# A change to a kernel

A Trainium2 kernel in raw Bass. Each change is traced through the code before it is run; then its result is given, and at the end why.

## The inputs

From the reference program:

~~~python
D_MODEL = 1024
BATCH = 1
SEQ = 256
DEPTH = 1
D_MIX = D_MODEL
HEAD_DIM = 64
SB_HEADS = 8
SB_WIDTH = SB_HEADS * HEAD_DIM
SG_HEADS = 8
SG_WIDTH = SG_HEADS * HEAD_DIM
D_IN = 3 * SB_WIDTH + 2 * SG_WIDTH
CHUNK = 128
Q_BLOCK = 128
N_GROUPS = 4
EXPERTS_PER_GROUP = 8
TOP_K = 2
D_EXPERT = 512
EPS = 1e-6
DA_HEADS = 4
DA_DIM = 64
NSA_HEADS = 8
NSA_GROUPS = 2
NSA_DIM = 64
NSA_CMP_BLOCK = 32
NSA_SEL_BLOCK = 64
NSA_TOPN = 16
NSA_WINDOW = 512
NSA_CMP_HIDDEN = 256
MEM_LEN = 256
CA_HEADS = 4
CA_DIM = 128
PEER_HEADS = 8
PEER_NKEYS = 128
PEER_EXPERTS = PEER_NKEYS * PEER_NKEYS
PEER_DKEY = 256
PEER_TOPK = 16
PEER_CHUNK = 128
DA_QK = DA_HEADS * 2 * DA_DIM
DA_V = DA_HEADS * 2 * DA_DIM
NSA_Q = NSA_HEADS * NSA_DIM
NSA_KV = 6 * NSA_GROUPS * NSA_DIM
NSA_G = NSA_HEADS * 3
IN_SIZES = (DA_QK, DA_QK, DA_V, NSA_Q, NSA_KV, NSA_G, D_MODEL, D_MODEL)
IN_TOTAL = DA_QK * 2 + DA_V + NSA_Q + NSA_KV + NSA_G + 2 * D_MODEL
_drawn_inputs = setup_inputs
def setup_inputs(seed=0):
    out = dict(first_inputs(seed))
    for name, value in second_inputs(seed + 1).items():
        if name != "x":
            out[name + "_2"] = value
    return out
def setup_inputs(seed=0):
    import zlib
    import numpy as np
    out = dict(_drawn_inputs(seed))
    spreads = {}
    factors = {'sg_norm_g': 4.612,
     'b_spatial': 3.265,
     'sb_out_norm_g': 3.105,
     'sg_out_norm_g': 3.976,
     'ffn_norm_g': 2.678,
     'b_router_group': 4.22,
     'b_router_expert': 4.327,
     'norm_mix_2': 4.17,
     'diff_subln_2': 5.756,
     'nsa_cmp_pos_2': 3.514,
     'nsa_ck_w1_2': 2.689,
     'nsa_ck_w2_2': 2.679,
     'norm_cross_2': 8.0,
     'norm_mem_2': 8.0,
     'norm_ffn_2': 45.961,
     'norm_final_2': 8.027}
    for name, (base, spread) in spreads.items():
        noise = np.random.default_rng([zlib.crc32(name.encode()), seed]).standard_normal(out[name].shape)
        drawn = base * np.exp(spread * noise) if base else spread * noise
        out[name] = __import__('jax').numpy.asarray(drawn.astype(out[name].dtype))
    for name, factor in factors.items():
        out[name] = (out[name] * factor).astype(out[name].dtype)
    return out
~~~

## The kernel

This version passes the check below. Parts that the changes do not touch are left out, as marked.

~~~python
from contextlib import ExitStack
import concourse.bass as bass
from concourse import mybir
F32 = mybir.dt.float32
F32R = mybir.dt.float32r
U32 = mybir.dt.uint32
ALU = mybir.AluOpType
ACT = mybir.ActivationFunctionType
AX = mybir.AxisListType.X
EPS = 1e-6
SLOTS = 64
LOWS_BEFORE_SUB = 45
TURN, TAKE = 50, 52
D = 1024
NC_CONST = dict(ident=128, tri=128, neg=128, m01=128, negu=128, neg1=128, one=128, dist=384, cmpb=128, cmpv=16,
# ... lines 16 to 19 left out
class Steps:
    def __init__(self, sem, names):
        self.sem, self.names, self.count = sem, list(names), 0
        self.value = {n: i + 1 for i, n in enumerate(self.names)}
        assert len(self.value) == len(self.names)
    def up(self, name):
        assert self.names[self.count] == name, (self.names[self.count], name)
        self.count += 1
        return self.sem, 1
    def at(self, name):
        return self.sem, self.value[name]
    def end(self):
        return self.sem, len(self.names)
class Own:
    def __init__(self, sem):
        self.sem, self.count = sem, 0
    def up(self):
        self.count += 1
        return self.sem, 1
    def at(self):
        return self.sem, self.count
class Bump:
    def __init__(self, t, lo, hi):
        self.t, self.at, self.hi = t, lo, hi
# ... lines 44 to 46 left out
        assert self.at <= self.hi, (self.at, self.hi)
        return a.rearrange(s, **kw) if s else a
def split_steps(u):
    return [f"{u}.{k}" for k in range(4)]
def program(nc, x, const, small, rows, w_in, w_sp, w_out, w_r, w_gate, w_up, w_down, mem, w_in2, ck1, ck2,
            w_a, w_b, w_out2, w_cq, w_ckv, w_co, w_pq, subk, peer_u, peer_v, fin2, out):
    with ExitStack() as ctx:
        place = {}
        def sb(name, shape, dt=F32):
            t = ctx.enter_context(nc.sbuf_tensor(name, shape, dt))
            place[name] = nc.sbuf_base - 4 * shape[1]
            return t
        def rounded(name, over, at, n):
            return nc.alloc_sbuf_tensor_at(name, [128, n], F32R, offset=place[over] + 4 * at)
        def sem(name):
            return ctx.enter_context(nc.semaphore(name))
        AR = sb("AR", [128, 8 * 4096])
        Wk = sb("Wk", [128, 9216])
        Hs = sb("Hs", [128, 2 * D])
        XSs = sb("XSs", [128, 2 * D])
        NTs = sb("NTs", [128, 8 * 256])
        CO = sb("CO", [128, sum(NC_CONST.values())])
# ... lines 69 to 74 stand in the diff
        def parts(t, widths):
            at, d = 0, {}
            for k, n in widths.items():
                d[k] = t[:, at:at + n]
                at += n
            return d
        co, sm, rw = parts(CO, NC_CONST), parts(SM, NC_SMALL), parts(RW, NC_ROWS)
        ident = co["ident"]
        H = Hs[:, :].rearrange("p (t d) -> p t d", t=2)
        XS = XSs[:, :].rearrange("p (t d) -> p t d", t=2)
        XZ = AR[:, 7 * 4096:7 * 4096 + 2048].rearrange("p (t d) -> p t d", t=2)
        NT = NTs[:, :].rearrange("p (c t) -> p c t", c=8)
        WR = Wk[:, 8900:9188].rearrange("p (c n) -> p c n", c=8)
        HI = [rounded(f"HI{i}", "AR", (4 + i) * 4096, 4096) for i in range(2)]
        LO = [rounded(f"LO{i}", "AR", i * 4096, 4096) for i in range(4)]
        XHt, XLt = rounded("XH", "XSs", 0, 2048), rounded("XL", "NTs", 0, 2048)
        X2 = tuple(v[:, :].rearrange("p (c t) -> p c t", c=8) for v in (XHt, XLt))
        def P(b, n=1):
            return PSt[:, b * 512:(b + n) * 512]
        def bc(ap, shape):
            return ap.broadcast_to(shape)
        def rows8(w):
# ... lines 97 to 100 left out
        ring = [sem(f"ring{i}") for i in range(7)]
# ... lines 102 to 104 left out
        for n, (name, src) in enumerate((("in0", w_in[0]), ("in1", w_in[1]), ("in2", w_in[2]), ("in4", w_in[4]),
# ... lines 106 to 111 left out
        for n, (name, src, half) in enumerate((
# ... lines 113 to 121 left out
        def raw(name):
            s = loads[name][1]
            return AR[:, s * 4096:s * 4096 + 4096] if s < 6 else Wk[:, 4800:8896]
        def load_piece(sp, name, behind=2):
# ... lines 126 to 128 left out
            src, dst = loads[name][0], raw(name)
            to = dst.rearrange("p (a n) -> p a n", a=src.shape[1]) if len(src.shape) == 3 else dst
# ... lines 131 to 137 left out
        def low_quarters(eng, name, highs, steps, quarters=range(4)):
            w, hi, lo = raw(name), HI[loads[name][2]][:, :], LO[loads[name][1]][:, :]
            for k in quarters:
                cs = slice(1024 * k, 1024 * k + 1024)
                eng.wait_ge(*highs.at(f"{name}.{k}"))
                eng.tensor_tensor(lo[:, cs], w[:, cs], hi[:, cs].bitcast(F32), ALU.subtract).then_inc(*steps.up(f"{name}.{k}"))
        def mm(pe, o, l, r, start, stop):
            return pe.matmul(o, l, r, start=start, stop=stop, skip_group_check=True)
# ... lines 146 to 186 left out
        def turn_act(act, X, gain, steps, tag, turned, name):
            for c in range(8):
                if c % 2 == 0:
                    act.wait_ge(*turned.at(f"{name}.{c // 2}"))
                act.activation(X[0][:, c, :], chunk(c), ACT.Copy, scale=1.0 if gain is None else gain[:, c:c + 1]).then_inc(
                    *steps.up(f"{tag}{c}"))
        def turn_dve(dve, X, gain, highs, steps, tag):
            for c in range(8):
                if c % 2 == 0:
                    dve.wait_ge(*highs.at(f"{tag}{c + 1}"))
                dve.scalar_tensor_tensor(X[1][:, c, :], chunk(c), 1.0 if gain is None else gain[:, c:c + 1],
                                         X[0][:, c, :].bitcast(F32), ALU.mult, ALU.subtract).then_inc(*steps.up(f"{tag}{c}"))
        def mean(dve, ss, width):
            return dve.tensor_scalar(ss, ss, 1.0 / width, EPS, ALU.mult, ALU.add)
        def square_sum(act, src, junk, ss):
            return act.activation(junk, src, ACT.Square, accum_out=ss)
        def square_sum_dve(dve, src, junk, ss):
            return dve.tensor_tensor_reduce(junk, src, src, 1.0, 0.0, ALU.mult, ALU.add, ss)
        def scaled(dve, o, i, s):
            return dve.tensor_scalar(o, i, s, None, ALU.mult)
        own, a_own = Own(sem("dve_own")), Own(sem("act_own"))
# ... lines 208 to 210 left out
        ld_x, ld_id, ld_sm, ld_co, ld_rw, ld_wr, ld_ws = (sem(f"ld_{n}") for n in ("x", "id", "sm", "co", "rw", "wr", "ws"))
        a_pe = Steps(sem("a_pe"), [*split_steps("turn"), *fours("q"), *fours("k"), "z0", "z1", "z2", *twos("v"), *twos("g"), *twos("u"),
                                   "sum0", "sum1", "sum2", "space", "pv", *split_steps("turn2"), "r00", "r01", "r10", "r11"])
        a_act = Steps(sem("a_act"), ["sq", "root", "xs0", "in0.0", "in0.1", "in0.2", *eights("x"), "in0.3", *split_steps("in1"), *fours("q"),
# ... lines 215 to 217 left out
        a_dve = Steps(sem("a_dve"), ["ss", "mean", "rstd", "xs1", "in0.0", "in0.1", *eights("x"), "in0.2", "in0.3", *split_steps("in1"),
# ... lines 219 to 222 left out
        a_pool = Steps(sem("a_pool"), ["ws"])
        wk = Bump(Wk, 0, 9200)
        w2 = Bump(AR, 6 * 4096, 8 * 4096)
        aq, ak = (wk(1024, "p (m t) -> p m t", m=4) for _ in range(2))
# ... lines 227 to 234 left out
        def mixers_sp(sp):
            sp.dma_start(H, x.rearrange("(t p) d -> p t d", p=128)).then_inc(ld_x, 16)
            sp.dma_start(CO[:, 0:128], const[:, 0:128]).then_inc(ld_id, 16)
            sp.dma_start(SM[:, :], small).then_inc(ld_sm, 16)
            load_piece(sp, "in0")
            sp.dma_start(CO[:, 128:], const[:, 128:]).then_inc(ld_co, 16)
            sp.dma_start(RW[:, 0:1536], rows).then_inc(ld_rw, 16)
# ... lines 242 to 252 left out
        def mixers_pe(pe):
# ... lines 254 to 266 left out
            for b, (kt, qt) in enumerate(blocks):
# ... lines 268 to 376 left out
        def mixers_dve(dve):
# ... lines 378 to 393 left out
            for b, (kt, qt) in enumerate(blocks):
# ... lines 395 to 398 left out
                if kt == qt:
                    v = s.rearrange("p (h t) -> p h t", h=8)
                    dve.wait_ge(*a_dve.at(f"sp{b}"))
                    dve.tensor_tensor(v, v, bc(co["m01"].unsqueeze(1), [128, 8, 128]), ALU.mult).then_inc(*a_dve.up(f"sp{b}m"))
# ... lines 403 to 410 left out
            for tt in range(2):
                t = dve.scalar_tensor_tensor(VG[:, tt, :], VG[:, tt, :], ST[:, 4 + tt:5 + tt], rw["sg"], ALU.mult, ALU.mult)
            t.then_inc(*a_dve.up("vg"))
            for b in (0, 2):
                v, zv = (t.rearrange("p (h t) -> p h t", h=8) for t in (T1[:, b * 1024:(b + 1) * 1024], P(2 * b, 2)))
                dve.wait_ge(*a_pe.at(f"sum{b}"))
                dve.tensor_tensor(v, zv, bc(co["neg"].unsqueeze(1), [128, 8, 128]), ALU.min).then_inc(*a_dve.up(f"min{b}"))
            dve.wait_ge(*a_pe.at("space"))
            dve.wait_ge(*a_act.at("u1"))
            for c in range(2):
                o = P(6, 2).rearrange("p (h c d) -> p h c d", h=8, c=2)[:, :, c, :]
                v, u = (t[:, c, a:].rearrange("p (h d) -> p h d", h=8) for t, a in ((MX, 512), (U1, 0)))
                dve.tensor_tensor(v, o, bc(sm["bsp"].unsqueeze(2), [128, 8, 64]), ALU.add).then_inc(*a_dve.up(f"mx{c}"))
                dve.wait_ge(*a_dve.at(f"mx{c}"))
                dve.tensor_tensor(v, v, u, ALU.mult).then_inc(*a_dve.up(f"mx{c}u"))
# ... lines 426 to 441 left out
        def mixers_pool(pool):
            pool.wait_ge(ld_ws, 16)
            pool.wait_ge(ld_co, 16)
            pool.tensor_tensor(WS, WS, bc(co["tri"].unsqueeze(1), [128, 8, 128]), ALU.mult).then_inc(*a_pool.up("ws"))
# ... lines 446 to 463 left out
        m_pe, m_act, m_dve = Steps(sem("m_pe"), m_pe_names), Steps(sem("m_act"), m_act_names), Steps(sem("m_dve"), m_dve_names)
        m_pool = Steps(sem("m_pool"), ["xl"])
        f_pe, f_act, f_dve = sem("f_pe"), sem("f_act"), sem("f_dve")
        f_ld = [sem(f"f_ld{i}") for i in range(3)]
        wk = Bump(Wk, 0, 4800)
        w2 = Bump(AR, 6 * 4096, 8 * 4096)
        XGH = rounded("XGH", "AR", 6 * 4096 + 6144, 2048)
# ... lines 471 to 486 left out
        PG = rounded("PG", "Wk", wk.at, 1024)[:, :].rearrange("p (b t n) -> p b t n", b=2, t=2)
        wk(1024)
        HP = wk(512, "p (b n) -> p b n", b=2)
        PT2 = rounded("PT2", "Wk", wk.at, 512)[:, :].rearrange("p (b n) -> p b n", b=2)
        wk(512)
        YH = rounded("YH", "Wk", wk.at, 1024)[:, :].rearrange("p (b n) -> p b n", b=2)
# ... lines 493 to 496 left out
        YL = rounded("YL", "AR", w2.at, 1024)[:, :].rearrange("p (b n) -> p b n", b=2)
        io = co["iota"]
        def experts_sp(sp):
            sp.wait_ge(*a_pe.at("r11"))
            for ex in range(32):
                for k, name in enumerate((f"eg{ex}", f"eu{ex}", f"ed{ex}")):
# ... lines 503 to 632 left out
        def route_dve(dve):
            steps = {
# ... lines 635 to 640 left out
                "ghot": lambda tt: dve.tensor_scalar(OG[:, tt, :], io[:, 0:4], XF[:, 0, tt, 0:1], None, ALU.is_equal),
                "gneg": lambda tt: scaled(dve, sc[:, 0, tt:tt + 1], M8[:, 0, tt, 0:1], -1.0),
                "gone": lambda tt: dve.reciprocal(sc[:, 2, tt:tt + 1], sc[:, 1, tt:tt + 1]),
                "masked": lambda tt: dve.tensor_tensor(EX[:, tt, :].rearrange("p (g n) -> p g n", g=4),
                                                       LG[:, tt, 4:36].rearrange("p (g n) -> p g n", g=4),
                                                       bc(OG[:, tt, :].unsqueeze(2), [128, 4, 8]), ALU.mult),
# ... lines 647 to 652 left out
                "share": lambda tt: dve.tensor_scalar(M8[:, 0, tt, 0:2], M8[:, 0, tt, 0:2], sc[:, 5, tt:tt + 1], sc[:, 2, tt:tt + 1],
                                                      ALU.mult, ALU.mult),
                "hot0": lambda tt: dve.tensor_scalar(OE[:, 0, tt, :], io[:, 0:8], XF[:, 1, tt, 0:1], None, ALU.is_equal),
                "hot1": lambda tt: dve.tensor_scalar(OE[:, 1, tt, :], io[:, 0:8], XF[:, 1, tt, 1:2], None, ALU.is_equal),
                "hots": lambda tt: dve.tensor_tensor(EX[:, tt, 0:8], OE[:, 0, tt, :], OE[:, 1, tt, :], ALU.add),
                "chosen": lambda tt: dve.tensor_tensor(SL[:, tt, :].rearrange("p (g n) -> p g n", g=4),
                                                       bc(EX[:, tt, 0:8].unsqueeze(1), [128, 4, 8]),
                                                       bc(OG[:, tt, :].unsqueeze(2), [128, 4, 8]), ALU.mult),
# ... lines 661 to 663 left out
                "gates": lambda tt: dve.tensor_tensor(CB[:, tt, :].rearrange("p (g n) -> p g n", g=4),
                                                      bc(EX[:, tt, 0:8].unsqueeze(1), [128, 4, 8]),
                                                      bc(OG[:, tt, :].unsqueeze(2), [128, 4, 8]), ALU.mult),
            }
            order = [*first, *second, *third]
            for k, name in enumerate(order):
# ... lines 670 to 679 left out
        def places_dve(dve, g):
            b = g % 2
            slot = bc(io[:, 0:64].unsqueeze(1), [128, 4, 64])
            for tt in range(2):
                pg = PG[:, b, tt, :].rearrange("p (e s) -> p e s", e=4)
                dve.tensor_tensor(pg, slot, bc(RK[:, tt, 4 * g:4 * g + 4].unsqueeze(2), [128, 4, 64]), ALU.is_equal).then_inc(
# ... lines 686 to 692 left out
        def experts_dve(dve):
# ... lines 694 to 711 left out
            dve.scalar_tensor_tensor(rkf, slf, -1000.0, P(0)[:, 0:64], ALU.mult, ALU.add).then_inc(*m_dve.up("rank0"))
# ... lines 713 to 720 left out
            dve.tensor_tensor(crf, crf, cbf, ALU.mult).then_inc(*m_dve.up("rest1"))
# ... lines 722 to 724 left out
            for ex in range(32):
# ... lines 726 to 733 left out
                dve.tensor_tensor(HM[:, b, :], SG[:, b, :], P(4 + b)[:, 256:512], ALU.mult).then_inc(*m_dve.up(f"h{ex}"))
# ... lines 735 to 741 left out
                dve.scalar_tensor_tensor(YL[:, b, :], P(6), SLOT_GATE[:, b:b + 1], YH[:, b, :].bitcast(F32), ALU.mult,
                                         ALU.subtract).then_inc(*m_dve.up(f"ys{ex}"))
# ... lines 744 to 748 left out
        def experts_pool(pool):
            pool.wait_ge(*m_act.at("xh"))
            pool.wait_ge(*m_pe.at("turn3"))
            pool.tensor_tensor(XHt[:, :], XSs[:, :], XGH[:, :].bitcast(F32), ALU.subtract).then_inc(*m_pool.up("xl"))
# ... lines 753 to 756 left out
        rest_places = [AR[:, 2 * 4096:3 * 4096], AR[:, 3 * 4096:4 * 4096], Wk[:, 4800:8896]]
# ... lines 758 to 761 left out
        def rest_sp(sp):
            with overflowed(sp):
                sp.wait_ge(*m_pe.at("add31"))
                for ex in range(32):
                    for k, (src, c) in enumerate(((w_gate[ex], 8), (w_up[ex], 8), (w_down[ex], 4))):
# ... lines 767 to 807 left out
        def rest_dve(dve):
            with overflowed(dve):
                for ex in range(32):
                    for tt in range(2):
                        dve.wait_ge(f_act, 4 * ex + tt + 1)
                        dve.wait_ge(f_pe, 10 * ex + 2 * tt + 2)
                        dve.scalar_tensor_tensor(RHM[:, tt, :], RSG[:, tt, :], CR[:, tt, ex:ex + 1], P(5 + 2 * tt), ALU.mult,
                                                 ALU.mult).then_inc(f_dve, 1)
# ... lines 816 to 827 left out
        def first_end_dve(dve):
# ... lines 829 to 836 left out
            for tt in range(2):
                t = dve.scalar_tensor_tensor(H[:, tt, :], H[:, tt, :], ST[:, tt:tt + 1], rw["fin1"], ALU.mult, ALU.mult)
# ... lines 839 to 853 left out
        for n in range(27):
# ... lines 855 to 858 left out
            if m is not None:
# ... lines 860 to 864 left out
            if m is not None:
                b_pe_names.append(f"turn{m}")
                b_act_names.append(f"pt{m}")
            for half in range(2):
                if half:
                    m = weighted(n - 3)
                    if m is not None:
# ... lines 872 to 888 left out
        b_dve_names += [*branch(0, ("sa", "sb", "sx")), *split_steps("kv0"), *eights("m"), *branch(1, ("sa", "sb", "sx")),
                        *split_steps("o20")]
        b_pe, b_act, b_dve = Steps(sem("b_pe"), b_pe_names), Steps(sem("b_act"), b_act_names), Steps(sem("b_dve"), b_dve_names)
        b_pool = Steps(sem("b_pool"), ["kp"])
        ld_c2 = sem("ld_c2")
        wk = Bump(Wk, 0, 9200)
        w2 = Bump(AR, 6 * 4096, 8 * 4096)
        bq, bk, qB, kV = (wk(1024, "p (m t) -> p m t", m=4) for _ in range(4))
# ... lines 897 to 904 left out
        OA = w2(1024, "p (t n) -> p t n", t=2)
# ... lines 906 to 922 left out
        MM = RW[:, :].rearrange("p (t d) -> p t d", t=2)
        MX2 = tuple(rounded(n, "AR", at, 2048)[:, :].rearrange("p (c t) -> p c t", c=8)
                    for n, at in (("MH", 6 * 4096), ("ML", 6 * 4096 + 2048)))
        junk = AR[:, 6 * 4096:6 * 4096 + 2048].rearrange("p (t d) -> p t d", t=2)
        ld_mem = sem("ld_mem")
# ... lines 928 to 946 left out
        def mixers2_pe(pe):
# ... lines 948 to 967 left out
            def piece_pe(i):
# ... lines 969 to 995 left out
                elif i == 7:
                    pe.wait_ge(*b_act.at("vc"))
                    vcb = bc(VC.rearrange("p (g d) -> p g d", g=2).unsqueeze(2), [8, 2, 4, 64])
# ... lines 999 to 1032 left out
            for n in range(27):
                if n < 24:
                    r, lq, rk, m, mk, _ = score_of(n)
# ... lines 1036 to 1040 left out
                if m is not None:
# ... lines 1042 to 1050 left out
                elif n == 15:
                    pe.wait_ge(*b_dve.at("oa"))
                    for c in range(4):
                        for tt in range(2):
                            t = tr(pe, P(4 + c // 2)[:, (c % 2) * 256 + tt * 128:(c % 2) * 256 + tt * 128 + 128],
                                   OA[:, tt, c * 128:c * 128 + 128])
                    t.then_inc(*b_pe.up("oturn"))
                m = weighted(n - 3)
                if m is not None:
# ... lines 1060 to 1088 left out
        def mixers2_act(act):
# ... lines 1090 to 1099 left out
            def evac(dst, tag, bank, scale=1.0):
                for m in range(4):
                    act.wait_ge(*b_pe.at(f"{tag}{m}"))
                    act.activation(dst[:, m, :], P(bank + m % 2)[:, 0:256], ACT.Copy, scale=scale).then_inc(*b_act.up(f"{tag}{m}"))
# ... lines 1104 to 1136 left out
            for n in range(27):
# ... lines 1138 to 1146 left out
                if m is not None:
# ... lines 1148 to 1154 left out
                elif n in (11, 12):
# ... lines 1156 to 1158 left out
                    for h in range(4):
                        t = square_sum(act, P(4 + tt)[:, h * 128:h * 128 + 128], OA[:, tt, h * 128:h * 128 + 128],
# ... lines 1161 to 1186 left out
        def mixers2_dve(dve):
# ... lines 1188 to 1199 left out
            for i in range(2):
                t = dve.tensor_tensor_reduce(S4[:, i, 0:64], lam[:, 128 * i:128 * i + 64], lam[:, 128 * i + 64:128 * i + 128], 1.0, 0.0,
                                             ALU.mult, ALU.add, lm[:, i:i + 1])
                t.then_inc(*b_dve.up(f"lam{i}"))
            dve.wait_ge(*b_act.at("lam"))
            dve.tensor_scalar(lm[:, 4:5], lm[:, 3:4], lm[:, 2:3], -0.2, ALU.subtract, ALU.add).then_inc(*own.up())
# ... lines 1206 to 1208 left out
            def piece_dve(i):
                if i == 0:
                    dve.wait_ge(*b_act.at("kv3"))
                    dve.tensor_tensor(KP[:, 0:16, :], kV[:, 0:2, :].rearrange("p g (c l) -> p (g c) l", l=32),
                                      bc(sm["pos"].unsqueeze(1), [128, 16, 32]), ALU.add).then_inc(*b_dve.up("tk"))
# ... lines 1214 to 1216 left out
                elif i == 8:
                    dve.wait_ge(*b_pe.at("spread"))
                    dve.tensor_tensor(BDV, P(6)[0:64, :], co["bd"][0:64, :], ALU.mult).then_inc(*b_dve.up("bd"))
                elif i == 10:
# ... lines 1221 to 1229 left out
                    dve.tensor_tensor(scf, scf, bc(csf[0].unsqueeze(2), [128, 16, 8]), ALU.subtract).then_inc(*b_dve.up("csub"))
                elif i == 12:
# ... lines 1232 to 1237 left out
                    dve.tensor_tensor(csf[3], csf[2], GT.rearrange("p t (h j) -> p (t h) j", j=3)[:, :, 0], ALU.mult).then_inc(
                        *b_dve.up("cgate"))
                elif i == 13:
                    for tt in range(2):
                        dve.tensor_tensor(SC[:, tt, :, :], SC[:, tt, :, :],
                                          bc(co["cmpv"][:, tt * 8:tt * 8 + 8].unsqueeze(1), [128, 8, 8]), ALU.mult).then_inc(
                            *b_dve.up(f"cval{tt}"))
                    dve.wait_ge(*b_dve.at("cval1"))
                    dve.tensor_tensor(scf, scf, bc(csf[3].unsqueeze(2), [128, 16, 8]), ALU.mult).then_inc(*b_dve.up("cw"))
            def weights(n):
                if n < 8:
# ... lines 1249 to 1257 left out
                    for tt, cs in tiles:
                        t = dve.scalar_tensor_tensor(S4[:, n % 4, cs], S4[:, n % 4, cs], den[:, n, tt:tt + 1], S4[:, (n + 1) % 4, cs],
                                                     ALU.mult, ALU.add)
                    t.then_inc(*b_dve.up(f"w{n}"))
                else:
# ... lines 1263 to 1267 left out
                    dve.tensor_tensor(den[:, n, :], den[:, n, :], GT[:, :, h * 3 + 1 + j], ALU.mult).then_inc(*b_dve.up(f"den{n}"))
# ... lines 1269 to 1272 left out
            for n in range(27):
# ... lines 1274 to 1276 left out
                if m is not None:
                    weights(m)
                if n < 24:
# ... lines 1280 to 1287 left out
                    dve.scalar_tensor_tensor(s, co["dist"], slope, P(n % 2)[:, 0:384], ALU.mult, ALU.add).then_inc(*b_dve.up(f"dist{n}"))
# ... lines 1289 to 1299 left out
                elif n == 14:
                    dve.wait_ge(*b_dve.at("orstd"))
                    for tt in range(2):
                        v, o = (t.rearrange("p (h d) -> p h d", h=4) for t in (OA[:, tt, :], P(4 + tt)))
                        t = dve.tensor_tensor(v, o, bc(ST[:, 16 + 4 * tt:20 + 4 * tt].unsqueeze(2), [128, 4, 128]), ALU.mult)
                    t.then_inc(*b_dve.up("oa"))
                elif n == 16:
                    dve.wait_ge(*b_pe.at("oturn"))
                    for c in range(4):
                        t = dve.tensor_scalar(OAT[:, c, :], P(4 + c // 2)[:, (c % 2) * 256:(c % 2) * 256 + 256], sm["g_sub"], 0.8,
                                              ALU.mult, ALU.mult)
# ... lines 1311 to 1326 left out
            def branches(tt):
                for j in range(2):
                    cs = slice(j * 512, j * 512 + 512)
                    dve.wait_ge(*b_pe.at(f"a{tt}{j}"))
                    dve.tensor_tensor(SGA[:, tt, cs], SGA[:, tt, cs], P(4 + j), ALU.mult).then_inc(*b_dve.up(f"sa{tt}{j}"))
                    dve.wait_ge(*b_pe.at(f"b{tt}{j}"))
                    dve.tensor_tensor(SGB[:, tt, cs], SGB[:, tt, cs], P(6 + j), ALU.mult).then_inc(*b_dve.up(f"sb{tt}{j}"))
                    dve.wait_ge(*b_dve.at(f"sb{tt}{j}"))
# ... lines 1335 to 1343 left out
        c_pe = Steps(sem("c_pe"), [*fours("k"), *split_steps("turnx"), "r00", "r01", "r10", "r11", *twos("v"), *split_steps("turnz"), *fours("q"), "score",
                                   *fours("turnp"), "o0", "o1", "w00", "w01", "w10", "w11"])
        c_act = Steps(sem("c_act"), [*fours("k"), *eights("x"), *split_steps("o21"), *split_steps("kv1"), "sqz", "rootz",
                                     *split_steps("cq"), *twos("v"), *eights("z"), *fours("q"), "soft", *fours("pt"),
                                     "o0", "o1", *split_steps("pq0"), *split_steps("pq1")])
        c_dve = Steps(sem("c_dve"), [*eights("x"), *split_steps("o21"), "r00", "r01", *split_steps("kv1"),
# ... lines 1350 to 1352 left out
        wk = Bump(Wk, 0, 9200)
        cqT, ckT = (wk(1024, "p (m t) -> p m t", m=4) for _ in range(2))
# ... lines 1355 to 1497 left out
                hc = 4 * ui + m
                p_pe_names.append(f"q{hc}")
                p_act_names.append(f"q{hc}")
                if m:
                    p_pe_names.append(f"key{hc - 1}")
                    p_act_names.append(f"key{hc - 1}")
            p_pe_names.append(f"key{hc}")
            p_act_names.append(f"key{hc}")
        p_pe = Steps(sem("p_pe"), [*p_pe_names, "t0", "t1", "t2"])
        p_act = Steps(sem("p_act"), [*p_act_names, "exp", "t0", "t1", "t2"])
        p_dve = Steps(sem("p_dve"), ["ss", "mean", "rstd", "xs1", *eights("x"), "ga0", "gc0", "ga1", "gc1", "ga2", "gc2", "sub", "gates"])
        p_pool = Steps(sem("p_pool"), [*split_steps("pq2"), *split_steps("pq3"), "gb0", "gl0", "gm0", "gb1", "gl1", "gm1", "gb2", "gl2", "gm2"])
        ld_sk = sem("ld_sk")
        RAW = Wk[:, 0:5120].rearrange("p (b n) -> p b n", b=5)
        TLt, THt = rounded("TL", "Wk", 0, 5120), rounded("TH", "Wk", 5120, 3072)
        TL, TH = TLt[:, :].rearrange("p (b n) -> p b n", b=5), THt[:, :].rearrange("p (b n) -> p b n", b=3)
        tile_in = [sem(f"tile_in{i}") for i in range(5)]
        t_high, t_low, did = sem("t_high"), sem("t_low"), sem("did")
        SKS = [Wk[:, at:at + 1024].rearrange("p (a n) -> p a n", a=8) for at in (5120, 7168)]
        QP = RW[:, 0:1024].rearrange("p (a t) -> p a t", a=4)
        b0 = Bump(CO, 128, 2000)
# ... lines 1519 to 1525 stand in the diff
        BS = b1(256, "p (a k) -> p a k", a=16)
        BJ = b1(256, "p (a k) -> p a k", a=16).bitcast(U32)
        BF = b1(512, "p (c a k) -> p c a k", c=2, a=16)
        DF = b1(256, "p (a k) -> p a k", a=16)
        BG = b1(256, "p (a k) -> p a k", a=16)
        II = b1(512, "p (c t n) -> p c t n", c=2, t=2)
        gs = b1(32, "p (k a) -> p k a", k=2)
        S = w2(4096, "p (a n) -> p a n", a=32)
        CA = w2(50 * 16, "p (a n) -> p a n", a=16)
        GA, GB, GC = (w2(1024, "p (t n j) -> p t n j", t=2, j=16) for _ in range(3))
        XH, XL = X2
        by_tt = lambda v: v.rearrange("p (t h) k -> p t h k", t=2)
        tsv, tfv = (v.rearrange("p (t h c) k -> p t h c k", t=2, c=2) for v in (TS, TF))
        spans = ((0, 1), (1, 2), (2, 3), (3, 4), (4, 5), (5, 8), (8, 16))
        def rows_of(v, tt, ui):
            return v[:, tt * 8 + 2 * ui:tt * 8 + 2 * ui + 2, :]
        def four(v):
            return v.rearrange("p (h k) j -> p h k j", h=2)
        def peer_sp(sp):
            for name, step in (("pq2", c_pe.at("q3")), ("pq3", c_pe.at("w11"))):
                sp.wait_ge(*step)
                load_piece(sp, name)
        def peer_pe(pe):
            pe.wait_ge(*p_act.at("xs0"))
            pe.wait_ge(*p_dve.at("xs1"))
            turn_pe(pe, XZ, p_pe, "turn")
            def keys(hc):
                m, b = hc % 4, 4 + hc % 4
                pe.wait_ge(*p_act.at(f"q{hc}"))
                if hc >= 4:
                    pe.wait_ge(*p_act.at(f"key{hc - 4}"))
# ... lines 1557 to 1559 left out
            for ui in range(4):
                lows = c_dve if ui < 2 else p_pool
                for m in range(4):
                    hc = 4 * ui + m
                    if hc >= 4:
                        pe.wait_ge(*p_act.at(f"q{hc - 4}"))
# ... lines 1566 to 1569 left out
                    if m:
                        keys(hc - 1)
                keys(hc)
        def pairs_turned_pe(pe):
            pe.wait_ge(*p_dve.at("gates"))
            bg = BG.rearrange("p (t h) k -> p t (h k)", t=2)
            for n, src in enumerate((II[:, 0], II[:, 1], bg)):
# ... lines 1577 to 1579 left out
        def peer_act(act):
# ... lines 1581 to 1583 left out
            square_sum(act, H[:, 0, :], XS[:, 0, :], ST[:, 0:1]).then_inc(*p_act.up("sq"))
            act.wait_ge(*p_dve.at("mean"))
            act.activation(ST[:, 0:2], ST[:, 0:2], ACT.Sqrt).then_inc(*p_act.up("root"))
            act.wait_ge(*p_dve.at("rstd"))
            act.activation(XZ[:, 0, :], H[:, 0, :], ACT.Copy, scale=ST[:, 0:1]).then_inc(*p_act.up("xs0"))
            turn_act(act, X2, sm["g_peer"], p_act, "x", p_pe, "turn")
            def keys(hc):
                v = S.rearrange("p (t a) n -> p t a n", t=2)[:, :, hc, :]
                act.wait_ge(*p_pe.at(f"key{hc}"))
                act.activation(v, P(4 + hc % 4)[:, 0:256].rearrange("p (t n) -> p t n", t=2), ACT.Copy).then_inc(*p_act.up(f"key{hc}"))
            for ui in range(4):
                if 1 <= ui < 3:
                    high_quarters(act, f"pq{ui + 1}", p_act)
                for m in range(4):
                    hc = 4 * ui + m
                    act.wait_ge(*p_pe.at(f"q{hc}"))
                    if hc >= 4:
                        act.wait_ge(*p_pe.at(f"key{hc - 4}"))
                    act.activation(QP[:, m, :], P(hc % 4)[:, 0:256], ACT.Copy).then_inc(*p_act.up(f"q{hc}"))
                    if m:
                        keys(hc - 1)
                keys(hc)
                if ui == 2:
                    high(act, 0)
                    high(act, 1)
        def high(act, i):
            act.wait_ge(tile_in[i % 5], 16 * (i // 5 + 1))
            if i >= 3:
                act.wait_ge(did, i - 2)
            act.activation(TH[:, i % 3], RAW[:, i % 5], ACT.Copy).then_inc(t_high, 1)
        def gates_exp_act(act):
# ... lines 1615 to 1621 stand in the diff
        def low(dve):
            i = lows_made.count
            dve.wait_ge(t_high, i + 1)
            dve.tensor_tensor(TL[:, i % 5], RAW[:, i % 5], TH[:, i % 3].bitcast(F32), ALU.subtract).then_inc(*lows_made.up())
        def top16(dve, src, vals, idx, rws, between):
            for k in (0, 8):
                for a in rws:
                    t = dve.max(vals[:, a, k:k + 8], src[:, a, :])
                t.then_inc(*own.up())
                between(dve)
                dve.wait_ge(*own.at())
                for a in rws:
                    t = dve.max_index(idx[:, a, k:k + 8], vals[:, a, k:k + 8], src[:, a, :])
                t.then_inc(*own.up())
                dve.wait_ge(*own.at())
                if k == 0:
                    for a in rws:
                        t = dve.match_replace(src[:, a, :], vals[:, a, 0:8], src[:, a, :], -3e38)
                    t.then_inc(*own.up())
                    between(dve)
                    dve.wait_ge(*own.at())
        def rows_reached(dve, ui):
# ... lines 1644 to 1646 left out
            for tt in range(2):
                p = rows_of(BF[:, 0], tt, ui).rearrange("p h k -> p (h k)")
                t = dve.tensor_tensor(GA[:, tt], bc(p.unsqueeze(2), [128, 32, 16]), bc(co["pst"].unsqueeze(1), [128, 32, 16]), ALU.is_ge)
            return t
        def row_keys(eng, ui):
            for tt in range(2):
                t = eng.tensor_tensor(four(GB[:, tt]), four(GA[:, tt]), bc(rows_of(DF, tt, ui).unsqueeze(2), [128, 2, 16, 16]), ALU.mult)
            return t
        def row_starts(eng):
            for tt in range(2):
                t = eng.tensor_tensor(GA[:, tt], GA[:, tt], bc(co["plen"].unsqueeze(1), [128, 32, 16]), ALU.mult)
# ... lines 1658 to 1660 left out
        def columns_hit(dve, ui, between):
# ... lines 1662 to 1668 left out
            dve.tensor_tensor(bq, pq, bq, ALU.subtract).then_inc(*own.up())
            dve.wait_ge(*own.at())
            for tt in range(2):
                t = dve.tensor_tensor(GC[:, tt], bc(bq[:, tt].unsqueeze(2), [128, 32, 16]),
                                      bc(co["iota"][:, 0:16].unsqueeze(1), [128, 32, 16]), ALU.is_equal)
            return t
        def column_keys(eng, ui):
            hs = slice(2 * ui, 2 * ui + 2)
            for tt in range(2):
                t = eng.tensor_tensor(four(GC[:, tt]), four(GC[:, tt]), bc(tfv[:, tt, hs, 1, :].unsqueeze(2), [128, 2, 16, 16]), ALU.mult)
# ... lines 1679 to 1681 left out
        def peer_dve(dve):
            dve.wait_ge(*c_dve.at("w11"))
            square_sum_dve(dve, H[:, 1, :], XS[:, 1, :], ST[:, 1:2]).then_inc(*p_dve.up("ss"))
            dve.wait_ge(*p_act.at("sq"))
            dve.wait_ge(*p_dve.at("ss"))
            mean(dve, ST[:, 0:2], D).then_inc(*p_dve.up("mean"))
            dve.wait_ge(*p_act.at("root"))
# ... lines 1689 to 1691 left out
            turn_dve(dve, X2, sm["g_peer"], p_act, p_dve, "x")
            for ui in range(4):
                between = low if ui >= 2 else nothing
                for half in range(2):
                    dve.wait_ge(*p_act.at(f"key{4 * ui + (2 * half + 1 if ui else 3)}"))
                    top16(dve, S, TS, TIi, [tt * 16 + 4 * ui + m for tt in range(2) for m in (2 * half, 2 * half + 1)], between)
                    if ui == 1:
                        low(dve)
                        if half == 0:
                            low(dve)
# ... lines 1702 to 1704 left out
                for a0, a1 in spans:
                    nb = 16 // (a0 + 1)
                    shape = [128, 2, a1 - a0, nb]
                    for tt in range(2):
                        dve.tensor_tensor(cav[:, tt, :, at:at + (a1 - a0) * nb].rearrange("p h (a b) -> p h a b", b=nb),
                                          bc(tsv[:, tt, hs, 0, a0:a1].unsqueeze(3), shape),
                                          bc(tsv[:, tt, hs, 1, 0:nb].unsqueeze(2), shape), ALU.add)
# ... lines 1712 to 1720 left out
                dve.tensor_tensor(dfv[:, :, :, 1:16], tfv[:, :, hs, 0, 1:16], tfv[:, :, hs, 0, 0:15], ALU.subtract)
                dve.tensor_copy(dfv[:, :, :, 0:1], tfv[:, :, hs, 0, 0:1])
                if ui:
                    dve.wait_ge(*p_pool.at(f"gl{ui - 1}"))
                    columns_hit(dve, ui - 1, between).then_inc(*p_dve.up(f"gc{ui - 1}"))
                    low(dve)
                top16(dve, CA, BS, BJ, [tt * 8 + h for tt in range(2) for h in (2 * ui, 2 * ui + 1)], low if ui else nothing)
                if ui:
                    dve.wait_ge(*p_pool.at(f"gm{ui - 1}"))
                    second_keys(dve, ui - 1)
                    low(dve)
# ... lines 1732 to 1735 left out
            low(dve)
            dve.wait_ge(*own.at())
            row_keys(dve, 3).then_inc(*own.up())
            low(dve)
            row_starts(dve).then_inc(*own.up())
            low(dve)
            dve.wait_ge(*own.at())
            columns_hit(dve, 3, low).then_inc(*own.up())
            low(dve)
            dve.wait_ge(*own.at())
            column_keys(dve, 3).then_inc(*own.up())
            low(dve)
# ... lines 1748 to 1750 left out
            dve.tensor_tensor(BG, BS, bc(BS[:, :, 0:1], [128, 16, 16]), ALU.subtract).then_inc(*p_dve.up("sub"))
            for _ in range(3):
                low(dve)
            dve.wait_ge(*p_act.at("exp"))
            dve.tensor_reduce(gs[:, 0, :], BG, AX, ALU.add).then_inc(*own.up())
            dve.wait_ge(*own.at())
            dve.reciprocal(gs[:, 1, :], gs[:, 0, :]).then_inc(*own.up())
            dve.wait_ge(*own.at())
            dve.tensor_tensor(BG, BG, bc(gs[:, 1, :].unsqueeze(2), [128, 16, 16]), ALU.mult).then_inc(*p_dve.up("gates"))
        def peer_pool(pool):
            low_quarters(pool, "pq2", p_act, p_pool)
            low_quarters(pool, "pq3", p_act, p_pool)
            for ui in range(4):
                if ui:
                    pool.wait_ge(*p_dve.at(f"gc{ui - 1}"))
                    column_keys(pool, ui - 1).then_inc(*p_pool.up(f"gm{ui - 1}"))
                if ui < 3:
                    pool.wait_ge(*p_dve.at(f"ga{ui}"))
                    row_keys(pool, ui).then_inc(*p_pool.up(f"gb{ui}"))
                    pool.wait_ge(*p_pool.at(f"gb{ui}"))
                    row_starts(pool).then_inc(*p_pool.up(f"gl{ui}"))
# ... lines 1772 to 1785 stand in the diff
            for i in range(257):
                if i < 256:
                    if i >= 5:
                        sp.wait_ge(did, i - 4)
                    sp.dma_start(RAW[:, i % 5], peer_u[i] if i < 128 else peer_v[:, i - 128, :]).then_inc(tile_in[i % 5], 16)
                k = i - 5
                if 0 <= k < 128:
                    sp.wait_ge(gelu_done, k + 1)
                    sp.dma_start(g_hold[k], GE[k % 3]).then_inc(g_out[k % 3], 16)
                j = i - 126
                if 0 <= j < 128:
                    if j == 0:
                        sp.wait_ge(pairs, 64)
                    sp.wait_ge(g_out[j % 3], 16 * (j // 3 + 1))
                    if j >= 7:
                        sp.wait_ge(w_low, j - 6)
                    sp.dma_start(GL[j % 7], g_hold[j]).then_inc(g_in[j % 7], 16)
                if i == 140:
                    sp.dma_start(NTs[:, 0:1024], fin2).then_inc(ld_fin, 16)
            sp.wait_ge(*e_dve.at("out"))
            sp.dma_start(out.rearrange("(t p) d -> p t d", p=128), XS).then_inc(st_out, 16)
            sp.wait_ge(st_out, 16)
        def dense_pe(pe):
            def up(i):
                o = P(4 + i % 4)[:, 0:256]
                pe.wait_ge(t_low, i + 1)
                if i < 4:
                    pe.wait_ge(*p_act.at(f"key{12 + i}"))
                else:
                    pe.wait_ge(gelu_done, i - 3)
                for c in range(8):
                    cs = slice(c * 128, c * 128 + 128)
# ... lines 1818 to 1830 stand in the diff
                pe.wait_ge(t_low, i + 1)
                pe.wait_ge(w_low, j + 1)
                if j == 0:
                    pe.wait_ge(stored, 64)
                for tt in range(2):
                    ts = slice(tt * 128, tt * 128 + 128)
                    for n in range(2):
                        ns = slice(n * 512, n * 512 + 512)
                        t = three(pe, P(2 * tt + n), WH[:, b, ts], WL[:, b, ts], TH[:, i % 3, ns], TL[:, i % 5, ns], j == 0, j == 127)
                t.then_inc(did, 1)
            for i in range(128):
# ... lines 1842 to 1849 stand in the diff
            def gelu(i):
                act.wait_ge(did, i + 1)
                if i >= 3:
                    act.wait_ge(g_out[i % 3], 16 * (i // 3))
                act.activation(GE[i % 3], P(4 + i % 4)[:, 0:256], ACT.Gelu).then_inc(gelu_done, 1)
            def store(g):
                act.wait_ge(pairs, g + 1)
                act.activation(C[:, 4 * g:4 * g + 4, :], P(g % 4).rearrange("p (k n) -> p k n", k=4), ACT.Copy).then_inc(stored, 1)
            def weight_high(j):
                act.wait_ge(gated, j + 1)
                if j >= 2:
                    act.wait_ge(did, 127 + j)
                act.activation(WH[:, j % 2, :], GL[j % 7], ACT.Copy).then_inc(w_high, 1)
            for i in range(255):
                if i >= 127:
                    weight_high(i - 127)
                if i + 2 < 256:
                    high(act, i + 2)
                if i == LOWS_BEFORE_SUB:
                    gates_exp_act(act)
                if i < 128:
# ... lines 1871 to 1895 stand in the diff
            for i in range(lows_made.count, 257):
                if i >= 129:
# ... lines 1898 to 1905 stand in the diff
                    h = H[:, tt, j * 512:(j + 1) * 512]
                    t = dve.tensor_tensor(h, P(2 * tt + j), h, ALU.add)
            t.then_inc(*e_dve.up("h"))
            dve.wait_ge(*e_dve.at("h"))
            square_sum_dve(dve, H[:, 1, :], XS[:, 1, :], ST[:, 1:2]).then_inc(*e_dve.up("ss"))
            dve.wait_ge(*e_act.at("sq"))
            dve.wait_ge(*e_dve.at("ss"))
            mean(dve, ST[:, 0:2], D).then_inc(*e_dve.up("mean"))
            dve.wait_ge(*e_act.at("root"))
            dve.reciprocal(ST[:, 0:2], ST[:, 0:2]).then_inc(*e_dve.up("rstd"))
            dve.wait_ge(*e_dve.at("rstd"))
            dve.wait_ge(ld_fin, 16)
            for tt in range(2):
# ... lines 1919 to 1930 stand in the diff
                pool.tensor_tensor(GL[j % 7], GL[j % 7], C[:, :, j], ALU.mult).then_inc(gated, 1)
        with nc.Block() as block:
            @block.sync
            def _(sp):
                mixers_sp(sp)
                experts_sp(sp)
                rest_sp(sp)
                mixers2_sp(sp)
                cross_sp(sp)
                peer_sp(sp)
                dense_sp(sp)
            @block.tensor
            def _(pe):
                mixers_pe(pe)
                experts_pe(pe)
                rest_pe(pe)
                mixers2_pe(pe)
                cross_pe(pe)
                peer_pe(pe)
                dense_pe(pe)
            @block.scalar
            def _(act):
# ... lines 1953 to 1961 left out
            def _(dve):
# ... lines 1963 to 1971 left out
            def _(pool):
# ... lines 1973 to 1977 left out
def constants():
# ... lines 1979 to 1988 left out
    d["neg1"] = -np.ones((128, 128))
    d["one"] = np.ones((128, 128))
# ... lines 1991 to 2012 left out
def layout(i):
# ... lines 2014 to 2030 left out
    qa, ka, va, qb, kv, gb, ga, gbb = np.split(w2, np.cumsum([512, 512, 512, 512, 768, 24, 1024]), axis=1)
# ... lines 2032 to 2068 left out
~~~

## The check

Each version is built for the chip and then run in the instruction-level simulator with its race detector on. The run must end, and the outputs must be finite and agree with the reference within bounds. A version can fail by a data race, a semaphore race, a deadlock, NaN or inf, wrong values, a read of memory that it has not written, or a refusal by the build. The simulator fills memory that was never written with NaN and refuses most reads of bytes that still belong to an earlier tile.

## Change 1, to the kernel above

~~~diff
--- before.py
+++ after.py
@@ -69,6 +69,7 @@
         SM = sb("SM", [128, sum(NC_SMALL.values())])
         RW = sb("RW", [128, 2048])
         ST = sb("ST", [128, 64])
+        GLT = sb("GLT", [128, 256], F32R)
         X8 = ctx.enter_context(nc.sbuf_tensor("X8", [128, 2, 2, 8], U32))
         FL = ctx.enter_context(nc.sbuf_tensor("FL", [128, 1], mybir.dt.int32))
         PSt = ctx.enter_context(nc.psum_tensor("PS", [128, 8 * 512], F32))
@@ -1519,7 +1520,9 @@
         b1 = Bump(AR, 0, 4096)
         wk = Bump(Wk, 8192, 9216)
         w2 = Bump(AR, 6 * 4096, 8 * 4096)
-        I1T, I2T, GTT = (wk(256) for _ in range(3))
+        I1T, I2T = (wk(256) for _ in range(2))
+        GHT = rounded("GHT", "Wk", wk.at, 256)
+        wk(256)
         TS = b0(512, "p (a k) -> p a k", a=32)
         TF = b0(512, "p (a k) -> p a k", a=32)
         TIi = b0(512, "p (a k) -> p a k", a=32).bitcast(U32)
@@ -1615,7 +1618,7 @@
             act.wait_ge(*p_dve.at("sub"))
             act.activation(BG, BG, ACT.Exp).then_inc(*p_act.up("exp"))
         def pairs_turned_act(act):
-            for n, dst in enumerate((I1T, I2T, GTT)):
+            for n, dst in enumerate((I1T, I2T, GHT[:, :])):
                 act.wait_ge(*p_pe.at(f"t{n}"))
                 act.activation(dst, P(n)[:, 0:256], ACT.Copy).then_inc(*p_act.up(f"t{n}"))
         lows_made = Own(t_low)
@@ -1772,14 +1775,20 @@
         g_hold = nc.dram_tensor("g_hold", (128, 128, 256), F32, kind="Internal").ap()
         GE = [RW[:, 1536:1792], RW[:, 1792:2048], wk(256)]
         GL = [CO[:, 128 + 256 * k:384 + 256 * k] for k in range(7)]
-        OA3, OB3 = ([v[:, at + 512 * k:at + 512 * k + 512].rearrange("p (k n) -> p k n", k=4) for k in range(3)]
-                    for v, at in ((RW, 0), (CO, 128)))
+        OA2, OBH, OBL = ([rounded(f"{n}{k}", v, at, 512)[:, :].rearrange("p (k n) -> p k n", k=4) for k, (v, at) in enumerate(homes)]
+                         for n, homes in (("OA", (("RW", 0), ("RW", 512))), ("OBH", (("CO", 128), ("CO", 640))),
+                                          ("OBL", (("RW", 1024), ("CO", 1152)))))
         WHt, WLt = rounded("WH", "RW", 0, 512), rounded("WL", "RW", 512, 512)
         WH, WL = (v[:, :].rearrange("p (b n) -> p b n", b=2) for v in (WHt, WLt))
         C = AR[:, :].rearrange("p (t n) -> p t n", t=256)
         g_out, g_in = [sem(f"g_out{i}") for i in range(3)], [sem(f"g_in{i}") for i in range(7)]
         ld_fin, st_out = sem("ld_fin"), sem("st_out")
-        pairs, marks_v, marks_p, stored = (sem(n) for n in ("pairs", "marks_v", "marks_p", "stored"))
+        marks, split, pairs, stored, gates_low, lows_gated = (
+            sem(n) for n in ("marks", "split", "pairs", "stored", "gates_low", "lows_gated"))
+        def group_at(i):
+            if 0 <= i < 68 and (i + 1) * 64 // 68 > i * 64 // 68:
+                return i * 64 // 68
+            return None
         gelu_done, gated, w_high, w_low = (sem(n) for n in ("gelu_done", "gated", "w_high", "w_low"))
         e_act, e_dve = Steps(sem("e_act"), ["sq", "root"]), Steps(sem("e_dve"), ["h", "ss", "mean", "rstd", "out"])
         def dense_sp(sp):
@@ -1818,13 +1827,14 @@
                     t = three(pe, o, TH[:, i % 3, cs], TL[:, i % 5, cs], XH[:, c, :], XL[:, c, :], c == 0, c == 7)
                 t.then_inc(did, 1)
             def take(g):
-                b = g % 3
-                pe.wait_ge(marks_v, g + 1)
-                pe.wait_ge(marks_p, g + 1)
+                b = g % 2
+                pe.wait_ge(split, g + 1)
                 if g >= 4:
                     pe.wait_ge(stored, g - 3)
                 for k in range(4):
-                    t = mm(pe, P(g % 4)[:, k * 128:k * 128 + 128], OA3[b][:, k, :], OB3[b][:, k, :], True, True)
+                    o = P(g % 4)[:, k * 128:k * 128 + 128]
+                    mm(pe, o, OA2[b][:, k, :], OBH[b][:, k, :], True, False)
+                    t = mm(pe, o, OA2[b][:, k, :], OBL[b][:, k, :], False, True)
                 t.then_inc(pairs, 1)
             def down(j):
                 b, i = j % 2, 128 + j
@@ -1842,8 +1852,9 @@
                 up(i)
                 if i == TURN:
                     pairs_turned_pe(pe)
-                if 0 <= i - TAKE < 64:
-                    take(i - TAKE)
+                g = group_at(i - TAKE - 2)
+                if g is not None:
+                    take(g)
             for j in range(128):
                 down(j)
         def dense_act(act):
@@ -1871,25 +1882,25 @@
                     gelu(i)
                 if i == TURN:
                     pairs_turned_act(act)
-                if 0 <= i - TAKE < 64:
-                    store(i - TAKE)
+                g = group_at(i - TAKE - 2)
+                if g is not None:
+                    store(g)
             act.wait_ge(*e_dve.at("h"))
             square_sum(act, H[:, 0, :], XS[:, 0, :], ST[:, 0:1]).then_inc(*e_act.up("sq"))
             act.wait_ge(*e_dve.at("mean"))
             act.activation(ST[:, 0:2], ST[:, 0:2], ACT.Sqrt).then_inc(*e_act.up("root"))
-        def mark(eng, o, tok):
-            return eng.tensor_scalar(o, io, I1T[:, tok:tok + 1], GTT[:, tok:tok + 1], ALU.is_equal, ALU.mult)
         def dense_dve(dve):
-            def marks(g):
+            def one_hot(o, keys, g):
+                return dve.tensor_tensor(o, bc(io.unsqueeze(1), [128, 4, 128]), bc(keys[:, 4 * g:4 * g + 4].unsqueeze(2), [128, 4, 128]),
+                                         ALU.is_equal)
+            def mark(g):
                 if g == 0:
                     dve.wait_ge(*p_act.at("t2"))
-                if g >= 3:
-                    dve.wait_ge(pairs, g - 2)
-                dve.tensor_tensor(OB3[g % 3], bc(io.unsqueeze(1), [128, 4, 128]),
-                                  bc(I2T[:, 4 * g:4 * g + 4].unsqueeze(2), [128, 4, 128]), ALU.is_equal)
-                for k in range(2):
-                    t = mark(dve, OA3[g % 3][:, k, :], 4 * g + k)
-                t.then_inc(marks_v, 1)
+                    dve.tensor_tensor(GLT[:, :], P(2)[:, 0:256], GHT[:, :].bitcast(F32), ALU.subtract).then_inc(gates_low, 1)
+                if g >= 2:
+                    dve.wait_ge(pairs, g - 1)
+                one_hot(OA2[g % 2], I1T, g)
+                one_hot(OBH[g % 2], I2T, g).then_inc(marks, 1)
             def weight_low(j):
                 dve.wait_ge(w_high, j + 1)
                 dve.tensor_tensor(WL[:, j % 2, :], GL[j % 7], WH[:, j % 2, :].bitcast(F32), ALU.subtract).then_inc(w_low, 1)
@@ -1898,8 +1909,9 @@
                     weight_low(i - 129)
                 if i < 256:
                     low(dve)
-                if 0 <= i - TAKE - 1 < 64:
-                    marks(i - TAKE - 1)
+                g = group_at(i - TAKE - 1)
+                if g is not None:
+                    mark(g)
             dve.wait_ge(did, 256)
             for tt in range(2):
                 for j in range(2):
@@ -1919,12 +1931,16 @@
                 t = dve.scalar_tensor_tensor(XS[:, tt, :], H[:, tt, :], ST[:, tt:tt + 1], NTs[:, 0:1024], ALU.mult, ALU.mult)
             t.then_inc(*e_dve.up("out"))
         def dense_pool(pool):
-            pool.wait_ge(*p_act.at("t2"))
+            pool.wait_ge(gates_low, 1)
             for g in range(64):
-                if g >= 3:
-                    pool.wait_ge(pairs, g - 2)
-                mark(pool, OA3[g % 3][:, 2, :], 4 * g + 2)
-                mark(pool, OA3[g % 3][:, 3, :], 4 * g + 3).then_inc(marks_p, 1)
+                ones = OBH[g % 2].bitcast(F32)
+                high, low = (bc(v[:, 4 * g:4 * g + 4].bitcast(F32).unsqueeze(2), [128, 4, 128]) for v in (GHT, GLT))
+                pool.wait_ge(marks, g + 1)
+                if g >= 2:
+                    pool.wait_ge(pairs, g - 1)
+                pool.tensor_tensor(OBL[g % 2], ones, low, ALU.mult).then_inc(lows_gated, 1)
+                pool.wait_ge(lows_gated, g + 1)
+                pool.tensor_tensor(OBH[g % 2], ones, high, ALU.mult).then_inc(split, 1)
             pool.wait_ge(stored, 64)
             for j in range(128):
                 pool.wait_ge(g_in[j % 7], 16 * (j // 7 + 1))
~~~

### Trace

1. Hunks in order.
 - `GLT = sb("GLT", [128, 256], F32R)`: 1024 new bytes per partition.
 - `GTT` in Wk becomes `GHT`, an F32R tensor at the same offset.
 - `pairs_turned_act` writes its third copy to `GHT[:, :]`.
 - `OA3, OB3` (three slots, F32) become `OA2`, `OBH`, `OBL` (two slots, F32R) over RW and CO. Semaphores become `marks, split, pairs, stored, gates_low, lows_gated`. `group_at` is new.
 - `take` waits on `split`, uses two slots, and issues two matmuls per token into bank g % 4.
 - PE, ACT and DVE loops use `group_at`.
 - DVE `mark` writes GLT once, then OA2 and OBH.
 - Pool writes OBL, then OBH in place.

2. Space. AR, Wk, Hs, XSs, NTs, RW and ST come to 32768+9216+2048+2048+2048+2048+64 = 50240 words, 200960 bytes. The Trainium skill's SBUF page gives about 208 KiB usable, so about 3,000 words remain for CO, SM, X8, FL and GLT. GLT takes 256 and X8 32. `Bump(CO, 128, 2000)` puts CO at about 2000 or more, but the full tables `NC_CONST` and `NC_SMALL` are left out, so the total cannot be formed. Some 700 words remain for the rest of CO and SM; nothing printed exceeds that.

3. Placement of GHT. `wk = Bump(Wk, 8192, 9216)`: I1T 8192–8448, I2T 8448–8704, then `rounded("GHT", "Wk", wk.at, 256)` at 8704 and `wk(256)` reserves 8704–8960. `GE`'s last `wk(256)` is 8960–9216, within the limit. TH ends at 5120+3072 = 8192, so there is no overlap. `place` is recorded inside `sb` right after each allocation, so adding GLT shifts no base wrongly.

4. Placement of the marks. OA2 is RW 0–512 and 512–1024; OBL0 RW 1024–1536; OBH CO 128–640 and 640–1152; OBL1 CO 1152–1664. GE starts at RW 1536. None overlap. Does `io` or an earlier tenant lie there? The older slots covered the same ranges, and `io` is still read by DVE after GL's range up to 1920 was in use, so it is outside. TS, TF and TIi occupied CO 128–1664: their pool reader `column_keys` ends with `gm2`, which DVE waits for in `dve.wait_ge(*p_pool.at(f"gm{ui - 1}"))`. QP in RW 0–1024 was read by PE matmuls before `t2`, and MATMULs complete in program order. `mark(0)` waits for `p_act.at("t2")`.

5. `group_at`. Condition: (i+1)·64//68 > i·64//68. i=0: 0 > 0 fails. i=1: 128//68=1 > 0, returns 0. i=17: 1152//68=16 against 1088//68=16, none. i=18: 1216//68=17, returns 16. i=67: 64 against 4288//68=63, returns 63. Each step rises by at most one from 0 to 64, so groups 0 to 63 appear once each, in order. DVE marks at i=54 to 120, PE and ACT take and store at 55 to 121; PE's loop has i up to 127. DVE's loop starts at `lows_made.count`, close to LOWS_BEFORE_SUB plus three, 48. The deciding assertion is left out, but a start at or below 54 is all that is required.

6. First trip. DVE `mark(0)` waits t2, then computes GLT from `P(2)[:, 0:256]` and GHT, with `then_inc(gates_low, 1)`. Question: can PE overwrite bank 2 or collide? Bank 2 is next written by `take(2)`, which waits `split` 3; pool gives that after `marks` 3, which follows GLT on DVE. `up` uses banks 4–7. ACT's `store(2)` follows `take(2)`. ACT's own read of bank 2 ended before t2. The bank is clear. One PSUM input only, so the operand rule holds.

7. Pool, g=0: waits `gates_low` 1 and `marks` 1. OBL0 = ones × low, increments `lows_gated`; `pool.wait_ge(lows_gated, g + 1)` holds the in-place OBH0 write until its reader is done. That also covers the warning that consecutive Pool instructions are no barrier between cores. `split` becomes 1. Is GHT ordered for pool? ACT t2 → DVE wait → `gates_low`. It is.

8. PE `take(0)` waits `split` 1. OA2 was written by DVE with no increment of its own; the increment is on the following OBH op. DVE is strict FIFO; the later op writes 512 elements and increments on completion, so OA2 has landed. The chain marks → pool → split carries it to PE.

9. Slot reuse. `mark(2)` waits `pairs` 1, given by the last matmul of `take(0)`; that follows `split` 1, so pool's accesses to slot 0 are over too. `mark(63)` waits `pairs` 62, `take(61)`, same parity. Pool's wait for `pairs, g - 1` covers OBL in the same way. Each of the six semaphores `marks, split, pairs, stored, gates_low, lows_gated` is incremented by one engine's compute instructions and grows by one, so no wait on them is ambiguous.

10. PSUM accumulation. Per k: `start=True` with OBH, then `start=False` with OBL onto the same 128 columns. The first clears the bank's bits and sets its own; the second adds. The next k clears bits but leaves data, and the former group has finished. PSUM page agrees. `take(4)` reuses bank 0 after `stored` 1.

11. Deadlock. Take i=75: 23·64//68=21 and 22·64//68=20, so ACT at 75 (index 75−54=21; 22·64//68=20 > 19) does `store(19)`. It needs `take(19)` after `up(75)`, which needs low(75), which needs high(75) from ACT trip 73. `mark(19)` sits at DVE trip 74 and needs `pairs` 18, `take(17)`, at PE trip 73 (index 19: 18 > 17). `up(73)` needs `gelu_done` 70, ACT trip 69. Every edge points back. `take(19)` needs `stored` 16, earlier on ACT. No cycle appears.

12. The far end. SP at i=126 waits `pairs` 64 for `take(63)` at PE trip 121, whose tiles up to 123 (for ACT's high) are loaded already by SP. GL's loads over OBH and OBL1 come after `pairs` 64, hence after pool's last writes and PE's reads. WH and WL over OA2 follow `stored` 64 through `gated`.

13. Values. OA2 is an exact 0/1; OBH is a 0/1 times an already rounded high; OBL takes the rounded remainder. The sum gives the gate to nearly fp32. The gate moves from the I1 side to the I2 side, and the outer product is unchanged: C[n1, n2] sums the same products.

14. Legality and names. Pool operands are all SBUF. Outputs are F32R from DVE, ACT and Pool, as the matmul's both operands need; bitcasts keep 4 bytes. `high, low` in `dense_pool` are local and its remaining printed body calls neither function. `marks` is now a semaphore; `mark` reads it as such. `pairs_turned_act` sees GHT. Two more semaphores are added; the full count is left out.

15. Weighing. No fault was found on any schedule. The riskiest new access is DVE's read of bank 2 for GLT, closed by `pe.wait_ge(split, g + 1)` behind `pool.wait_ge(gates_low, 1)`; next is the in-place OBH, closed by `pool.wait_ge(lows_gated, g + 1)`. What remains is the unformed space total. The forecast is a pass.

Verdict before the run: it passes the check (chance of passing: 88 in 100).

### Result

The version passed the check. It also gave the right result on a Trainium2 chip.

## Why change 1 passed

A near version deadlocked:

~~~text
DeadlockException: Deadlock detected!
simulate(): machine quiescent with 17 timeline(s) still parked — deadlock:
  core 0 I-1155: parked on SemWait { wait: SyncWait { sync_type: semaphore, id: 166, ant_name: Some("pairs"), wait_mode: sem_ge_imm, wait_value: Some(64), wait_reg: None }, receive_overhead_ns: 0 }
  core 0 I-13154: parked on SemWait { wait: SyncWait { sync_type: semaphore, id: 150, ant_name: Some("t_low"), wait_mode: sem_ge_imm, wait_value: Some(128), wait_reg: None }, receive_overhead_ns: 12 }
[cut]
~~~

From that version to this one:

~~~diff
--- before.py
+++ after.py
@@ -1787,6 +1787,6 @@
             sem(n) for n in ("marks", "split", "pairs", "stored", "gates_low", "lows_gated"))
         def group_at(i):
-            if 0 <= i < 74 and (i + 1) * 64 // 74 > i * 64 // 74:
-                return i * 64 // 74
+            if 0 <= i < 68 and (i + 1) * 64 // 68 > i * 64 // 68:
+                return i * 64 // 68
             return None
         gelu_done, gated, w_high, w_low = (sem(n) for n in ("gelu_done", "gated", "w_high", "w_low"))
~~~

The easiest break is a cycle between SP's loads and PE's takes. In `dense_sp`, trip 126 loads tile 126 and then meets `sp.wait_ge(pairs, 64)` at j = 0; tile 127 is loaded only one trip later. So `take(63)` must not stand behind `up(127)`.

The guard is `if 0 <= i < 68` in `group_at`, called as `group_at(i - TAKE - 2)`. Its last index, 67, puts `take(63)` at PE trip 121, behind `up(121)`. That needs `t_low` 122, hence tile 121, which SP has already loaded.

With 74, the last index is 73 and `take(63)` falls at PE trip 127, behind `up(127)`, whose `pe.wait_ge(t_low, i + 1)` asks for 128. The message shows both ends: I-1155 parked on `pairs` 64 and I-13154 on `t_low` 128. The engines are not printed, but the code prints two waits for `pairs` 64, SP's and the one in ACT's `store(63)`; with 74 the latter stands at ACT trip 127, behind `high(127)` of trip 125, which itself waits for tile 127, so the parked one is SP's. The only printed wait for `t_low` 128 is PE's. Tile 127 waits behind SP, SP waits for `take(63)`, and `take(63)` waits for tile 127. The rule comes from the code's own queue order, and the message confirms it.

The trace in hindsight. The forecast was right. Step 12 decided it: SP's wait for `pairs` 64 set against `take(63)` at PE trip 121. The middle-trip cycle check of step 11 recounts correctly.

Step 4 is false where it says `io` "is still read by DVE after GL's range up to 1920 was in use". The last read is in `mark(63)`, before `pairs` reaches 64, and GL loads follow that. `columns_hit` reads `co["iota"]` while TS, TF and TIi hold CO 128–1664, and the older OB3 covered 128–1664 too.

Step 5's start of 48 rested on left-out lines. Step 2's total rested on left-out tables; the build and the chip run settle the space doubt. Step 8's landing of OA2 behind the next DVE op is a reading, and the simulator raised no race.

To carry over. When work is spread over more trips of a pipelined loop, find the trip of its last unit on every engine, and check that no input of that trip is loaded behind a wait for that unit's own completion count.
